# A change to a kernel

A Trainium2 kernel in raw Bass. Each change is traced through the code before it is run; then its result is given, and at the end why.

## The inputs

From the reference program:

~~~python
D_MODEL = 1024
BATCH = 1
SEQ = 256
DEPTH = 2
D_MIX = D_MODEL
D_CONV = D_MIX // 4
D_LRU = D_MIX // 4
D_ATTN = D_MIX // 2
CONV_KERNEL = 31
LRU_HEADS = 4
LRU_HEAD_DIM = D_LRU // LRU_HEADS
LRU_CONV = 4
LRU_C = 8.0
HEAD_DIM = 64
N_Q_HEADS = D_ATTN // HEAD_DIM
N_KV_HEADS = 2
GQA_REP = N_Q_HEADS // N_KV_HEADS
KV_DIM = N_KV_HEADS * HEAD_DIM
WINDOW = 128
BLOCK = 128
REL_BUCKETS = 32
REL_MAX_DIST = 128
D_FF = 2816
ALPHA = (2.0 * DEPTH) ** 0.25
BETA = (8.0 * DEPTH) ** -0.25
LN_EPS = 1e-5
D_IN = 2 * D_CONV + 2 * D_LRU + D_ATTN + 2 * KV_DIM
DEPTH_2 = 1
GRID_W = 64
CTX_LEN = 256
ATT_HEADS = 8
ATT_KV_HEADS = 2
ATT_GROUPS = ATT_HEADS // ATT_KV_HEADS
ATT_DIM = ATT_HEADS * HEAD_DIM
KV_DIM_2 = ATT_KV_HEADS * HEAD_DIM
ROPE_BASE = 10000.0
ATT_SCALE = HEAD_DIM ** -0.5
NEG_INF = -1e30
RWKV_HEADS = 8
RWKV_DIM = RWKV_HEADS * HEAD_DIM
DECAY_LORA = 64
ICL_LORA = 64
GATE_LORA = 128
GN_EPS = 64e-5
N_EXPERTS = 32
TOP_K = 4
D_EXPERT = D_MODEL
SWIGLU_LIMIT = 7.0
def setup_inputs(seed=0):
    out = dict(first_inputs(seed))
    for name, value in second_inputs(seed + 1).items():
        if name != "x":
            out[name + "_2"] = value
    return out
def setup_inputs(seed=0):
    import zlib
    import numpy as np
    out = dict(_drawn_inputs(seed))
    spreads = {}
    factors = {'conv_dw_b': 3.121,
     'conv_ln_b': 4.797,
     'lru_ba': 6.479,
     'lru_bx': 8.0,
     'attn_sinks': 8.0,
     'g_post_ffn_2': 4.015,
     'att_sinks_2': 8.0,
     'w2_f_2': 3.088,
     'ln_x_b_2': 3.653,
     'b_router_2': 2.857,
     'b_gate_up_2': 8.0,
     'b_down_2': 8.0}
    for name, (base, spread) in spreads.items():
        noise = np.random.default_rng([zlib.crc32(name.encode()), seed]).standard_normal(out[name].shape)
        drawn = base * np.exp(spread * noise) if base else spread * noise
        out[name] = jnp.asarray(drawn.astype(out[name].dtype))
    for name, factor in factors.items():
        out[name] = (out[name] * factor).astype(out[name].dtype)
    return out
~~~

## The kernel

This version passes the check below. Parts that the changes do not touch are left out, as marked.

~~~python
from contextlib import ExitStack
import math
import numpy as np
import concourse.bass as bass
from concourse import mybir
F32 = mybir.dt.float32
BF16 = mybir.dt.bfloat16
I32 = mybir.dt.int32
ALU = mybir.AluOpType
ACT = mybir.ActivationFunctionType
AX = mybir.AxisListType
P = 128
T = 256
D = 1024
KD = D // P
# ... lines 16 to 38 left out
NSEQ = 2
# ... lines 40 to 64 left out
KEPT = 3
X_PARTS = ((0, 4), (4, KD))
Y_PARTS = {1: ((0, D),), 0: ((0, D // 2), (D // 2, D))}
KEPT_AT = UP0 + AGAIN
UP_AT = KEPT_AT + KEPT
# ... lines 70 to 77 left out
    at, out = 0, {}
# ... lines 79 to 97 left out
def steps(*names):
    return {name: n + 1 for n, name in enumerate(names)}
def constants():
# ... lines 101 to 107 left out
        at, n = CON[name]
# ... lines 109 to 139 left out
    put("iota", np.broadcast_to(np.where(slot < CAP, slot, 1e9), (P, P)))
# ... lines 141 to 155 left out
def bass_two_blocks(nc, weights, vectors, consts, x_t, ctx_t, moe_bias, out, stop=99):
    ctx = ExitStack()
    with ctx:
        def sb(name, shape, dt=F32):
            return ctx.enter_context(nc.sbuf_tensor(name, shape, dt))
        def sem(name):
            return ctx.enter_context(nc.semaphore(name))
        ps = ctx.enter_context(nc.psum_tensor("ps", [P, 8, 512], F32))
        ring = sb("ring", [P, RING, BLK])
        vec = sb("vec", [P, NVEC])
        con = sb("con", [P, NCON])
        X = sb("X", [P, KD, T])
# ... lines 168 to 173 stand in the diff
        def C(name):
            at, m = CON[name]
            return con[:, at:at + m]
        ident = C("ident")
        def area(start, *shape):
            n = int(np.prod(shape))
            a = arena[:, start:start + n]
            if len(shape) == 1:
                return a, start + n
            names = "abcd"[:len(shape)]
            return a.rearrange("p (" + " ".join(names) + ") -> p " + " ".join(names),
                               **{k: s for k, s in zip(names[1:], shape[1:])}), start + n
        o = 0
        XH, o = area(o, 2, D)
# ... lines 188 to 225 left out
        HTT, _ = area(4096, FCH, 2, T)
        SIL = [area(at, 2, P)[0] for at in (9758, 10044)]
        HTK = [area(at, 2, P)[0] for at in (10303, 10562)]
        S1, _ = area(10818, 4, P)
        S2, _ = area(11330, 4, P)
        S3X, _ = area(28788, 4, P)
        S4, _ = area(29300, 4, P)
        U2, _ = area(11842, T)
        U3, _ = area(29812, T)
        U4T, _ = area(30068, T)
        HS, _ = area(26260, 2, 4 * P)
        XR, _ = area(27284, 4, P)
        NB, _ = area(27796, 1)
        P1T, _ = area(2048, T)
        US, _ = area(2048, 512)
        U4, _ = area(2560, 512)
        P1K, _ = area(3072, 512)
        P7K, _ = area(3584, 512)
        HSQ_C, _ = area(LAST_T, KD, T)
        HC, _ = area(12288, KD, T)
        HX, _ = area(28308, KD, T)
        HSQ, _ = area(8192, KD, T)
        SH, _ = area(0, 15, NSEQ, T)
        ZS, _ = area(14336, ZSLOTS, T + 2)
        G, _ = area(15932, 16, T)
# ... lines 251 to 256 left out
        VK, o = area(o, 4, P)
        assert o <= 24124
# ... lines 259 to 267 stand in the diff
        NM2, SS2 = SM[:, 232:240], SM[:, 240:248]
        MX = SM[:, 248:256]
        ES2 = SM[:, 256:264]
        DN2 = SM[:, 264:272]
        SK2 = SM[:, 272:280]
        NONE = SM[:, 280:536]
        Z0, Z0B = SM[:, 536:551], SM[:, 551:566]
        AT, o = area(o, 4, T)
        RS, o = area(o, NSEQ, T)
        S2s = [area(8192, 4, 4 * P)[0], area(26260, 4, 4 * P)[0]]
        P2, _ = area(12288, 4, 4, P)
        KK, _ = area(8192, 4, 8 * CH)
        BF, _ = area(10240, 4, 8 * CH)
        LL, _ = area(12288, 4, 8 * CH)
# ... lines 282 to 288 left out
        AR, _ = area(20028, 4, 8, 2, CH)
        KF, _ = area(26260, 4, 8 * CH)
        Y, _ = area(28308, 4, T)
        UVS = (area(29332, 8, CH)[0], area(29844, 8, CH)[0])
        WW0, _ = area(7680, 4, CH)
        U0, _ = area(7936, 4, CH)
        STT, _ = area(26004, 4, CH)
# ... lines 296 to 301 left out
        MG, _ = area(0, KD, T)
# ... lines 303 to 316 left out
        YO, _ = area(20028, 4, T)
        YQ, _ = area(21052, 4, T)
        YB, _ = area(22076, 4, T)
        HT, _ = area(2048, 2, D)
        XT, _ = area(4096, 2, D)
# ... lines 322 to 334 left out
        HB12 = area(2048, 2 * D)[0].bitcast(BF16)
        HB3 = take(D).bitcast(BF16)
# ... lines 337 to 342 left out
        WG, CB = take(KD, EXPERTS), take(EXPERTS)
        assert o <= 25748
# ... lines 345 to 353 stand in the diff
        MS, SD2, RD2 = (SM[:, at:at + 4].rearrange("p (n w) -> p n w", n=2) for at in (566, 570, 574))
        ON = area(25748, P)[0].bitcast(BF16).rearrange("p (n s) -> p n s", n=2)
# ... lines 356 to 358 left out
        HTF, _ = area(20028, 2, D)
        XE, _ = area(17980, KD * P)
        AC, _ = area(19004, D)
        TG, _ = area(30356, 512)
        AT_, _ = area(0, D)
        YBE, _ = area(1024, D)
# ... lines 365 to 370 left out
        BR, _ = area(26260, 3 * D)
        T3a, _ = area(29332, 3 * D // 2)
        T3 = T3a[:, :].bitcast(BF16)
        B3a, _ = area(14336, 3 * D // 2)
        B3 = B3a[:, :].bitcast(BF16)
        IOTA = {False: C("iota"), True: C("bucket")}
# ... lines 377 to 385 left out
        block_used = sem("block_used")
# ... lines 387 to 416 left out
        EX_STEP = steps("a", "r", "inverse", "a_ctx", "inverse_ctx", "inverse_x", "a_x", "r_x")
        up_gated = sem("up_gated")
        m_done, mt_ready, bk_done, bk_ready, vm_ready = (sem(n) for n in ("m_done", "mt_ready", "bk_done", "bk_ready", "vm_ready"))
        ec_ready, w_done, w_ready, d_done, xz_ready, z_first = (sem(n) for n in ("ec_ready", "w_done", "w_ready", "d_done", "xz_ready", "z_first"))
        dt_done, xt_ready = sem("dt_done"), sem("xt_ready")
# ... lines 422 to 428 stand in the diff
        onehot_ready, gather_done, xe_ready = sem("onehot_ready"), sem("gather_done"), sem("xe_ready")
        xs_ready, xs_turned = sem("xs_ready"), sem("xs_turned")
        selg_ready, seld_ready, clipped, sigm_ready, glu_done = (sem(n) for n in ("selg_ready", "seld_ready", "clipped", "sigm_ready", "glu_done"))
        comb_done, comb_read, pt_turned, pte_ready = (sem(n) for n in ("comb_done", "comb_read", "pt_turned", "pte_ready"))
# ... lines 433 to 445 stand in the diff
             "y_inverse", "y_scaled", "rw_ready", "wg_ready", "first_chosen", "turn_ready", "to_ready",
# ... lines 447 to 507 left out
        def outputs(B):
            return 4 * (B // 8) + max(0, B % 8 - 3)
# ... lines 510 to 554 left out
        def _(sp):
            for first, end in X_PARTS:
                cols = slice(first * BLK // KD, end * BLK // KD)
                sp.dma_start(X[:, first:end, :], x_t[:, first:end, :]).then_inc(x_loaded if end == KD else first_part, 16)
                sp.dma_start(ring[:, 0, cols], weights[0, :, cols]).then_inc(slot_loaded[0] if end == KD else first_part, 16)
            sp.dma_start(ring[:, 1, :], weights[1, :, :]).then_inc(slot_loaded[1], 16)
            for s in range(2, 4):
                sp.dma_start(ring[:, s, :], weights[STORED[s], :, :]).then_inc(slot_loaded[s], 16)
            sp.dma_start(con[:, 0:con_slot], consts[:, 0:con_slot]).then_inc(con_loaded, 16)
            for s in range(4, RING):
                sp.dma_start(ring[:, s, :], weights[STORED[s], :, :]).then_inc(slot_loaded[s], 16)
            sp.dma_start(vec[:, :], vectors).then_inc(vec_loaded, 16)
            sp.dma_start(con[:, con_slot:], consts[:, con_slot:]).then_inc(vec_loaded, 16)
            def ordered(first, end):
                for b in range(first, end):
                    if b in HELD:
                        continue
                    sp.wait_ge(block_used, b - RING + 1)
                    stored = STORED[b] if b < KEPT_AT else b - UP_AT + UP0 if b < SPARE_AT else b - RW_AT + UP0 + UP_BLOCKS // 2
                    sp.dma_start(ring[:, b % RING, :], weights[stored, :, :]).then_inc(slot_loaded[b % RING], 16)
            def expert_block(who, j, s):
                at = 0
                for part in SLOTS[s]:
                    n = part.shape[1]
                    sp.dma_start(part, weights[who * EXPERT_BLOCKS + (MOE0 + j), :, at:at + n]).then_inc(slot_of(s), 16)
                    at += n
# ... lines 581 to 589 stand in the diff
                expert_block(0, j, j)
            expert_block(1, 1, 13)
            sp.wait_ge(mg_half, 2)
            expert_block(0, 11, 11)
            for j in range(2, RING):
                sp.wait_ge(block_used, MOE_AT + j - RING + 1)
                expert_block(0, j, j)
            for j in range(7, 9):
                sp.wait_ge(f_tok, j - 4)
                expert_block(0, j, j)
            sp.wait_ge(mask_ready, 2)
            sp.wait_ge(pe_step, PE_STEP["pos_done"])
            expert_block(1, 2, 14)
            for j in range(3, EXPERT_BLOCKS):
                g = EXPERT_BLOCKS + j
                sp.wait_ge(block_used, MOE_AT + g - SLOT_COUNT + 1)
                expert_block(1, j, g % SLOT_COUNT)
            sp.wait_ge(dve_step, DVE_STEP["turns_kept"])
            with sp.Fori(0, LAPS) as K:
                for i in range(GROUP):
                    who = chosen(K * GROUP + (FIRST + i))
                    for j in range(EXPERT_BLOCKS):
# ... lines 612 to 617 stand in the diff
                    who = chosen(E)
                    for j in range(EXPERT_BLOCKS):
                        sp.wait_ge(block_used, E * EXPERT_BLOCKS + (MOE_AT + j + 1 - EXPERT_BLOCKS))
                        expert_block(who, j, (EXPERTS * EXPERT_BLOCKS + j) % SLOT_COUNT)
            parts = [(n, first, end) for n in (1, 0) for first, end in Y_PARTS[n]]
            for step, (n, first, end) in zip(("y_half1", "y_half0", "y_rest0"), parts):
                sp.wait_ge(dve_step, DVE_STEP[step])
                sp.dma_start(out[:, n * D + first:n * D + end], YT[:, n, first:end]).then_inc(out_stored, 16)
            sp.wait_ge(out_stored, 16 * len(parts))
        @block.gpsimd
        def _(pool):
            pool.wait_ge(dve_step, DVE_STEP["rv_ready"])
            pool.wait_ge(block_used, FFN_AT[0] + 2 * FCH)
            pool.dma_start(rel_scratch, RV[0:HEADS, :].unsqueeze(1).broadcast_to([HEADS, P, 384])).then_inc(rv_stored, 16)
            pool.wait_ge(rv_stored, 16)
            for h in range(HEADS):
                band = bass.AP(rel_scratch.tensor, h * P * 384 + 127, [[383, P], [1, 256]])
                own = bass.AP(rel_scratch.tensor, h * P * 384 + 127 + P, [[383, P], [1, P]])
# ... lines 636 to 639 left out
            def keys_scaled(half):
                pool.wait_ge(dve_step, DVE_STEP["ahead_done"])
# ... lines 642 to 647 left out
            for Q in range(PAIRS):
                level = C(("level_f", "level_b")[Q // 4]).rearrange("p (n e) -> p n e", n=6)
                for n in range(1, 6):
                    if n == 3 and Q in (3, 4):
                        keys_scaled(Q - 3)
                    for x in range(2):
# ... lines 654 to 659 left out
                        nc.gpsimd.tensor_tensor(EBS[x][:, edge_slot(Q, n), :, :], edges_of(Q, x)[:, :, :],
                                                level[:, n, :].unsqueeze(1).broadcast_to([P, 4, CH]), ALU.mult).then_inc(edge_cut, 1)
# ... lines 662 to 668 stand in the diff
            mm = nc.tensor.matmul
            def loaded(b):
# ... lines 671 to 686 left out
            def ffn(n, base):
# ... lines 688 to 694 left out
                def first_chunk():
# ... lines 696 to 699 left out
                    for h, which, first, end in turns:
# ... lines 701 to 714 left out
                        if h and end == KD:
                            last.then_inc(block_used, 1)
                        elif which:
                            last.then_inc(prod_done, 1)
                def product(q, left, right):
                    for k in range(4):
                        last = mm(ps[:, bank[q], 0:T], left[:, k, :], right[:, :, k, :], start=(k == 0), stop=(k == 3))
                    if q == 3:
                        last.then_inc(block_used, 2)
                    elif q in (1, 2, 6, 7):
                        last.then_inc(prod_done, 1)
                def turn_hidden(j, h):
# ... lines 727 to 729 left out
                    if j == 2 and h == 0 and n == 0:
                        pe.wait_ge(dve_step, DVE_STEP["rv_ready"])
# ... lines 732 to 734 left out
                def chunk(j):
# ... lines 736 to 745 left out
                    if j == 1:
                        pe.wait_ge(con_loaded, 16)
                        if n == 3:
                            pe.wait_ge(act_step, ACT_STEP["ctx_std"])
# ... lines 750 to 763 left out
                    if j == 2 and n == 0:
                        pe.wait_ge(vec_loaded, 32)
                        pe.wait_ge(ht_ready, 4)
                        mm(ps[0:HEADS, 4, 0:P], V("rel_bias", 0, HEADS)[0:32, :], C("bucket")[0:32, :],
                           start=True, stop=True).then_inc(pe_step, 1)
# ... lines 769 to 951 left out
            def second():
# ... lines 953 to 994 left out
                def up(br, src, b, first, end, bank):
                    blk = (UP_AT, RW_AT)[br] + b
                    if first == 0:
                        loaded(blk)
                        if br == 0 and b:
                            pe.wait_ge(vm_ready, len(CHUNKS))
                    w = W(blk, 4)
                    for i in range(first, end):
                        dd, k = divmod(i, 4)
                        dt = 4 * b + dd
                        last = mm(ps[:, bank + dd // 2, (dt % 2) * T:(dt % 2 + 1) * T], w[:, k, dd * P:(dd + 1) * P], src[:, k, :], start=(k == 0), stop=(k == 3))
                    if end == 16:
                        last.then_inc(block_used, 1)
# ... lines 1008 to 1162 left out
                def state_output(B):
# ... lines 1164 to 1171 left out
                    if with_output(B):
# ... lines 1173 to 1175 left out
                        last.then_inc(y_done, 1)
# ... lines 1177 to 1208 left out
                for Q in range(PAIRS):
# ... lines 1210 to 1224 left out
                    if Q == 0:
                        pe.wait_ge(tile_done, len(CTX_BLOCKS) + len(X_BLOCKS))
                        pe.sem_inc(block_used, 1)
# ... lines 1228 to 1262 left out
                up(0, AT, 0, 0, 2, 6)
                state_inward(B)
                up(0, AT, 0, 2, 5, 6)
                solved(B)
                turned_keys_values(B + 1)
                up(0, AT, 0, 5, 9, 6)
                state_output(B)
                up(0, AT, 0, 9, 14, 6)
                values_inward(B + 1)
                up(0, AT, 0, 14, 16, 6)
# ... lines 1273 to 1315 stand in the diff
                        for hp in range(2):
# ... lines 1317 to 1331 stand in the diff
                    pe.wait_ge(x_tok, x_part(n, end))
                    for k in range(first, end):
                        last = nc.tensor.transpose(ps[:, 4 + 2 * n + k // 4, (k % 4) * P:(k % 4 + 1) * P], XT[:, n, k * P:(k + 1) * P], ident)
# ... lines 1335 to 1341 left out
                def keep_clock(bank, count):
                    for i in range(count):
                        mm(ps[:, bank, P:2 * P], ident, ident, start=True, stop=True, skip_group_check=True)
                pe.wait_ge(act_step, ACT_STEP["tok_copied"])
                for n in range(2):
                    for kq in range(2):
                        if n == 0:
                            pe.wait_ge(mg_half, kq + 1)
                        for b in range(OUT_BLOCKS):
# ... lines 1351 to 1355 left out
                            if n and kq:
                                last.then_inc(block_used, 1)
                        if n and kq == 0:
                            features_across(0, 0, KD)
                    if n == 0:
                        last.then_inc(out_done, 1)
                pe.wait_ge(dve_step, DVE_STEP["wg_ready"])
                for k in range(KD):
                    last = mm(ps[:, 1, 96:96 + EXPERTS], ADA[:, 24 + k:25 + k, 1].broadcast_to([P, P]), wr[:, k, :], start=(k == 0), stop=(k == KD - 1))
                last.then_inc(pe_step, 1)
# ... lines 1366 to 1388 stand in the diff
                mm(counts, C("ones"), MK[:, 1, :], start=False, stop=True, skip_group_check=True).then_inc(pe_step, 1)
                def gather(E, i, wide):
                    if isinstance(E, int) and E + i == 0:
                        pe.wait_ge(dve_step, DVE_STEP["first_chosen"])
# ... lines 1393 to 1414 left out
                def across(E, i, wide):
# ... lines 1416 to 1420 left out
                    else:
                        pe.sem_inc(xs_turned, 1)
# ... lines 1423 to 1438 left out
                def turns_across():
                    pe.wait_ge(dve_step, DVE_STEP["turn_ready"])
# ... lines 1441 to 1445 left out
                    last.then_inc(pe_step, 1)
                def turns_placed():
                    pe.wait_ge(dve_step, DVE_STEP["to_ready"])
                    pe.wait_ge(act_step, ACT_STEP["tt_ready"])
# ... lines 1450 to 1453 left out
                    mm(ps[0:96, 4, 5 * TURNS:6 * TURNS], C("pick"), TO[:, :], start=True, stop=True).then_inc(pe_step, 1)
                def expert(E, i, wide=False, after=False, ahead=False, extra=False):
                    first = isinstance(E, int) and E + i == 0
                    late = not (first or wide or extra)
                    def products(bank, stationary, chooser, column, block, between=None, biased=None):
# ... lines 1459 to 1465 left out
                        for kq in range(2):
                            pairs = [(k, half) for half in range(2) for k in range(4)] if wide else [(k, half) for k in range(4) for half in range(2)]
                            for k, half in pairs:
# ... lines 1469 to 1475 left out
                                if k == 3:
                                    last.then_inc(block_used, 1)
# ... lines 1478 to 1517 left out
                    for q in range(8 if wide else 4):
                        last = nc.tensor.transpose(ps[:, (6 if wide else 4) + q // 4, (q % 4) * P:(q % 4 + 1) * P], AC[:, q * P:(q + 1) * P], ident)
# ... lines 1520 to 1529 left out
                    pe.wait_ge(seld_ready, E + (i + 1))
# ... lines 1531 to 1537 stand in the diff
                expert(0, 1)
                for i in range(FIRST, EXPERTS):
# ... lines 1540 to 1561 left out
        def _(act):
            A = nc.scalar.activation
            def first_constants():
# ... lines 1565 to 1568 left out
                act.wait_ge(act_step, ACT_STEP["lam_abs"])
                A(LT[:, 1, :], LT[:, 0, :], ACT.Exp, scale=-1.0).then_inc(act_step, 1)
                act.wait_ge(act_step, ACT_STEP["lam_exp"])
            def ffn(n, base):
                def silu(j, h):
                    if j == 0:
                        if h == 0:
                            act.wait_ge(prod_done, made(n, 1, 0))
                        else:
                            act.wait_ge(block_used, base + 2)
# ... lines 1579 to 1596 left out
                if n == 3:
                    act.wait_ge(pe_step, PE_STEP["ctx_ms"])
# ... lines 1599 to 1614 left out
            def ada_rows(m):
                act.wait_ge(block_used, ADA_AT[m] + ADA_PART[m])
# ... lines 1617 to 1694 left out
            def second():
# ... lines 1696 to 1819 left out
                act.wait_ge(pe_step, PE_STEP["kk_sum"])
# ... lines 1821 to 1832 left out
                act.wait_ge(block_used, KEPT_AT - RING + 1)
# ... lines 1834 to 1838 left out
                act.wait_ge(block_used, KEPT_AT - RING + 2)
# ... lines 1840 to 1854 left out
                def values(B):
                    act.wait_ge(bk_done, B + 1)
                    if B > 1:
                        act.wait_ge(s_done, states(B - 2))
                        if with_output(B - 2):
                            act.wait_ge(y_done, outputs(B - 2))
# ... lines 1861 to 1910 left out
                        totals_later(Q // 4)
                B = len(CHUNKS) - 2
# ... lines 1913 to 1937 stand in the diff
                act.wait_ge(bias_cut, 3)
                A(T3[0:96, :], BR[0:96, :], ACT.Copy).then_inc(bias_cut, 1)
# ... lines 1940 to 1943 left out
            def moe():
                def root(n, which, bias):
                    A(SD2[:, n, which:which + 1], MS[:, n, which:which + 1], ACT.Sqrt, bias=bias, scale=1.0 / D).then_inc(std_done, 1)
# ... lines 1947 to 1951 left out
                dump, eps = GR[:, :], EPS2[:, 1:2]
                act.wait_ge(out_done, 1)
# ... lines 1954 to 1965 left out
                act.wait_ge(block_used, OUT_AT + OUT_BLOCKS // 2)
                squared(ps[:, 2, :], dump[:, 0:512], PART2[:, 0:1])
                act.wait_ge(ms_ready, 3)
                A(PART2[:, 1:2], PART2[:, 0:1], ACT.Identity, scale=1.0 / D, bias=eps).then_inc(ms_ready, 1)
                act.wait_ge(block_used, OUT_AT + OUT_BLOCKS)
# ... lines 1971 to 1976 left out
                A(PART2[:, 3:4], PART2[:, 2:3], ACT.Identity, scale=1.0 / D, bias=eps).then_inc(ms_ready, 1)
                features_copied(1, 4, KD)
# ... lines 1979 to 1986 stand in the diff
                    act.wait_ge(gather_done, E + (i + 1))
# ... lines 1988 to 1991 left out
                def across(E, i, wide):
                    act.wait_ge(xs_turned, E + (i + 1))
                    if wide:
                        act.wait_ge(xs_ready, E + (i + 1))
                        act.sem_inc(xe_ready, 1)
                    else:
                        A(XE[:, 0:512], ps[:, 3, :], ACT.Copy).then_inc(xe_ready, 1)
                def expert(E, i, wide=False, ahead=False, extra=False):
                    n = 512 if wide else 256
                    kept = (PTEB if parted(E, i) else PTES)[1 if extra else i % 2]
                    for c in range(2):
                        act.wait_ge(clipped, E * 2 + (2 * i + c + 1))
                        act.wait_ge(glu_done, E * 2 + (2 * i + c + 1))
                        A(SGM[:, 0:n], TG[:, 0:n], ACT.Sigmoid, scale=1.702).then_inc(sigm_ready, 1)
# ... lines 2006 to 2020 left out
                    act.wait_ge(block_used, E * EXPERT_BLOCKS + (MOE_AT + (i + 1) * EXPERT_BLOCKS))
# ... lines 2022 to 2034 left out
                act.wait_ge(pe_step, PE_STEP["turn_done"])
# ... lines 2036 to 2049 left out
                for q, n in enumerate((1, 0)):
# ... lines 2051 to 2053 left out
                    A(SS[:, 2 + n:3 + n], SS[:, n:n + 1], ACT.Sqrt, bias=EPS2[:, 1:2], scale=1.0 / D).then_inc(act_step, 1)
# ... lines 2055 to 2064 left out
        def _(dve):
            v = nc.vector
            chain = [0]
            def link(ins):
                chain[0] += 1
                ins.then_inc(dve_chain, 1)
                dve.wait_ge(dve_chain, chain[0])
            acc8 = ps[:, 0:4, :].rearrange("p b (a t) -> p (b a) t", a=2)
            def decay_and_bias():
                dve.wait_ge(act_step, ACT_STEP["lam_exp"])
# ... lines 2075 to 2094 left out
            def ffn(n, base):
# ... lines 2096 to 2120 left out
                def hidden(j, h):
                    dve.wait_ge(silu_ready, token_half(n, j, h))
                    if j:
                        dve.wait_ge(ht_done, token_half(n, j - 1, h))
                        up = ct[:, h, :, 1 - gate_up(base + 2 * j)[1], :]
                    else:
                        up = ps[:, (5, bank[7])[h], T:2 * T].rearrange("p (l e) -> p l e", l=2)
# ... lines 2128 to 2285 left out
            def mixer(l):
# ... lines 2287 to 2336 left out
                dve.sem_inc(lru_in, 1)
# ... lines 2338 to 2342 left out
                dve.sem_inc(conv_ready, 1)
# ... lines 2344 to 2356 left out
                v.tensor_tensor(CV[:, :, :], CV[:, :, :], ST[:, 2, 0:T].unsqueeze(1).broadcast_to([P, 2, T]), ALU.subtract).then_inc(cc_ready, 1)
                dve.wait_ge(cstd_ready, l + 1)
                link(v.reciprocal(ST[:, 3, 0:T], ST[:, 1, 0:T]))
                v.tensor_tensor(CV[:, :, :], CV[:, :, :], ST[:, 3, 0:T].unsqueeze(1).broadcast_to([P, 2, T]), ALU.mult).then_inc(cnorm_ready, 1)
# ... lines 2361 to 2371 left out
            def context_scales():
# ... lines 2373 to 2376 left out
                dve.wait_ge(act_step, ACT_STEP["ctx_std"])
                link(v.reciprocal(RS[:, 0, :], RS[:, 0, :]))
            def context_normed():
                normed(HC, HC, 0)
                dve.sem_inc(dve_step, 1)
# ... lines 2382 to 2390 left out
            def second():
# ... lines 2392 to 2423 left out
                dve.wait_ge(act_step, ACT_STEP["h_std"])
# ... lines 2425 to 2428 left out
                dve.sem_inc(dve_step, 1)
# ... lines 2430 to 2433 left out
                adaptive(16, 48)
# ... lines 2435 to 2440 stand in the diff
                    v.tensor_tensor(dst, ps[:, t // 2, (t % 2) * T:(t % 2 + 1) * T], C("sin"), ALU.mult)
                    link(v.tensor_tensor(src, src, C("cos"), ALU.mult))
# ... lines 2443 to 2460 left out
                for t in range(4):
                    last = v.tensor_scalar(KK[:, t, :], SH[:, 4 + t, :, :].rearrange("p s t -> p (s t)"), V("k_k", t), None, ALU.mult)
                last.then_inc(dve_step, 1)
                shift(20, 5)
                dve.wait_ge(act_step, ACT_STEP["kk_std"])
# ... lines 2466 to 2468 left out
                dve.sem_inc(dve_step, 1)
# ... lines 2470 to 2500 left out
                dve.sem_inc(st_ready, 1)
                def gated(b):
                    dve.wait_ge(block_used, UP_AT + b + 1)
                    g = G[:, 4 * b:4 * b + 4, :].rearrange("p (b a) t -> p b (a t)", a=2)
                    v.tensor_tensor(g, g, ps[:, 6 - 4 * b:8 - 4 * b, :], ALU.mult).then_inc(up_gated, 1)
                def decayed(t):
                    link(v.tensor_tensor_scan(LL1[t][:, ::-1], RESET[:, :, :].rearrange("p c e -> p (c e)"), KF1[:, t, ::-1], 0.0, ALU.mult, ALU.add))
                def ahead(t, n):
                    if n == 1:
                        if t == 0:
                            dve.wait_ge(block_used, KEPT_AT + 2 - RING + 1)
# ... lines 2512 to 2522 left out
                    elif n == 5:
                        v.tensor_tensor(KS[:, t, :], KS[:, t, :], KF1[:, t, T:2 * T], ALU.add)
                        link(v.tensor_tensor(BF1[:, t, :], BF1[:, t, :], KK[:, t, :], ALU.mult))
                        if t == 3:
                            dve.sem_inc(dve_step, 1)
# ... lines 2528 to 2599 left out
                def state(B):
                    x, c = B % 2, CHUNKS[B]
                    dve.wait_ge(s_done, states(B))
                    if B in (8, 12):
                        dve.wait_ge(act_step, ACT_STEP[("pc_ctx", "pc_x")[B // 4 - 2]])
                    new = STS[1 - x]
                    link(v.tensor_tensor(new[:, :, :], STS[x][:, :, :], ps[:, 4, 256:512].rearrange("p (a b) -> p a b", a=4), ALU.add))
                    v.tensor_tensor(new[:, :, :], new[:, :, :], PC[:, :, c].unsqueeze(2).broadcast_to([P, 4, CH]), ALU.mult).then_inc(st_ready, 1)
                def output(B):
                    dve.wait_ge(y_done, outputs(B))
# ... lines 2610 to 2615 left out
                def chunk_end(B):
# ... lines 2617 to 2620 left out
                    if not with_state(B):
                        dve.wait_ge(y_read, outputs(B))
                        if B < 8:
                            dve.sem_inc(st_ready, 1)
                            link(v.memset(STT[:, :, :], 0.0))
                            dve.sem_inc(st_ready, 1)
                        else:
                            link(v.tensor_copy(YO[:, :, :], Y[:, :, :]))
                            dve.sem_inc(st_ready, 1)
# ... lines 2630 to 2675 left out
                for x in range(2):
                    last_turned(PAIRS - 1, x)
# ... lines 2678 to 2684 stand in the diff
                last.then_inc(dve_step, 1)
                dve.wait_ge(pe_step, PE_STEP["y_mean"])
                y2 = YO[:, :, :].rearrange("p (b a) t -> p b (a t)", b=2)
                link(v.tensor_tensor(y2, y2, ps[:, 0:2, :], ALU.subtract))
                dve.sem_inc(dve_step, 1)
                dve.wait_ge(pe_step, PE_STEP["rb_sum"])
                link(v.tensor_tensor(YB[:, :, :], SH[:, 8:12, 1, :], ps[:, 4:6, :].rearrange("p b (a t) -> p (b a) t", a=2), ALU.mult))
                gate = ps[:, 6:8, :].rearrange("p b (a t) -> p (b a) t", a=2)
                dve.wait_ge(pe_step, PE_STEP["gl_done"])
                for t in range(4):
                    v.scalar_tensor_tensor(out=YB[:, t, :], in0=YB[:, t, :], scalar=V("ln_x_b", t), in1=gate[:, t, :], op0=ALU.add, op1=ALU.mult)
                dve.wait_ge(act_step, ACT_STEP["y_std"])
                v.reciprocal(YQ[:, 1, 0:16], YQ[:, 0, 0:16]).then_inc(dve_step, 1)
                for t in range(4):
                    last = v.scalar_tensor_tensor(out=YO[:, t, :], in0=YO[:, t, :], scalar=V("ln_x_w", t), in1=gate[:, t, :], op0=ALU.mult, op1=ALU.mult)
                link(last)
                dve.wait_ge(pe_step, PE_STEP["y_back"])
# ... lines 2702 to 2707 stand in the diff
                    dve.wait_ge(block_used, RW_AT + 1 + b)
                    g = G[:, 8 + 4 * b:12 + 4 * b, :]
                    link(v.tensor_tensor(g.rearrange("p (b a) t -> p b (a t)", a=2), g.rearrange("p (b a) t -> p b (a t)", a=2), ps[:, 4 + 2 * b:6 + 2 * b, :], ALU.mult))
                    v.tensor_tensor(MG[:, 4 * b:4 * b + 4, :], G[:, 4 * b:4 * b + 4, :], g, ALU.add).then_inc(mg_half, 1)
# ... lines 2712 to 2718 left out
            def moe():
                ones = C("ones")[:, 0:EXPERTS]
# ... lines 2721 to 2733 left out
                def norms(n):
# ... lines 2735 to 2742 left out
                    v.tensor_tensor(HTF[:, n, :], XT[:, n, :], GFR, ALU.mult).then_inc(f_tok, 1)
# ... lines 2744 to 2746 left out
                def shifted_tokens(n):
                    dve.wait_ge(f_tok, 1 + 2 * n)
                    v.scalar_tensor_tensor(out=HTF[:, n, :], in0=HTF[:, n, :], scalar=RD2[:, n, 1:2], in1=SHR, op0=ALU.mult, op1=ALU.add).then_inc(f_tok, 1)
# ... lines 2750 to 2774 left out
                def select(dst, chosen, done):
                    v.tensor_scalar(dst[0:96, :], C("ones")[0:96, :], chosen, None, ALU.mult).then_inc(done, 1)
# ... lines 2777 to 2786 left out
                def turns_counted():
# ... lines 2788 to 2821 left out
                    dve.wait_ge(act_step, ACT_STEP["lg_exp"])
# ... lines 2823 to 2828 left out
                def turns_read():
                    dve.wait_ge(pe_step, PE_STEP["place_done"])
# ... lines 2831 to 2837 left out
                    dve.sem_inc(dve_step, 1)
                def expert(E, i, wide=False, ahead=False, extra=False):
# ... lines 2840 to 2844 left out
                    dve.wait_ge(block_used, used)
                    select(SELD, C("pick")[0:96, 0:1] if first else PICK[0:96, column(E, i)], seld_ready)
                    for c in range(2):
                        dve.wait_ge(block_used, E * EXPERT_BLOCKS + (MOE_AT + i * EXPERT_BLOCKS + 4 * c + 4))
# ... lines 2849 to 2875 left out
                    if parted(E, i):
                        output_cut(i)
# ... lines 2878 to 2884 stand in the diff
                shifted_tokens(0)
                v.tensor_copy(ident_b, ident)
# ... lines 2887 to 2889 left out
                dve.wait_ge(pe_step, PE_STEP["cb_done"])
# ... lines 2891 to 2894 left out
                dve.wait_ge(pe_step, PE_STEP["rank_done"])
                ranked(0).then_inc(dve_step, 1)
                shifted_tokens(1)
                dve.wait_ge(pe_step, PE_STEP["pos_done"])
# ... lines 2899 to 2902 left out
                dve.wait_ge(pe_step, PE_STEP["turn_done"])
                v.tensor_tensor(TO[:, :], ps[:, 3, 0:TURNS], C("iota")[:, 0:TURNS], ALU.is_equal).then_inc(dve_step, 1)
# ... lines 2905 to 2914 left out
                        add_expert(extra + EXPERTS, 0, n, y_all)
                with dve.Else():
# ... lines 2917 to 2923 stand in the diff
                    link(v.reciprocal(SS[:, 4 + n:5 + n], SS[:, 2 + n:3 + n]))
                    if n:
# ... lines 2926 to 2963 left out
        at, n = VEC[name]
# ... lines 2965 to 2989 left out
    at = 0
# ... lines 2991 to 3048 left out
        at = MOE0 + e * EXPERT_BLOCKS
# ... lines 3050 to 3070 left out
~~~

## The check

Each version is built for the chip and then run in the instruction-level simulator with its race detector on. The run must end, and the outputs must be finite and agree with the reference within bounds. A version can fail by a data race, a semaphore race, a deadlock, NaN or inf, wrong values, a read of memory that it has not written, or a refusal by the build. The simulator fills memory that was never written with NaN and refuses most reads of bytes that still belong to an earlier tile.

## Change 1, to the kernel above

~~~diff
--- before.py
+++ after.py
@@ -168,6 +168,7 @@
         EPS2 = sb("EPS2", [P, 4])
         arena = sb("arena", [P, 30868])
         rel_scratch = nc.dram_tensor("rel_scratch", [HEADS, P, 384], F32, kind="Internal").ap()
+        row_scratch = nc.dram_tensor("row_scratch", [4 * KD, P], F32, kind="Internal").ap()
         def V(name, i=0, n=None):
             at, m = VEC[name]
             return vec[:, at + i:at + i + (1 if n is None else n)]
@@ -259,9 +260,8 @@
         SM, o = area(24124, 600)
         ADA = SM[:, 0:96].rearrange("p (c s) -> p c s", s=2)
         GS = SM[:, 112:128].rearrange("p (k s) -> p k s", s=2)
-        GF = SM[:, 128:136]
-        GP = SM[:, 136:144]
-        GQ = SM[:, 144:152]
+        GP, GF, GH, GQ = (SM[:, at:at + KD] for at in (112, 120, 128, 136))
+        ROWS = SM[:, 112:144]
         PC = SM[:, 152:184].rearrange("p (t c) -> p t c", t=4)
         TOT = SM[:, 184:216].rearrange("p (t c) -> p t c", t=4)
         M2 = SM[:, 216:232].rearrange("p (h a) -> p h a", a=2)
@@ -345,9 +345,9 @@
         YT, _ = area(20028, 2, D)
         GR, _ = area(23100, D)
         TT, _ = area(22076, 4, P)
-        GPR, _ = area(10240, D)
-        GFR, _ = area(11264, D)
-        SHR, _ = area(12288, D)
+        ROW3, _ = area(10240, 3 * D)
+        GPR, GFR, SHR = (ROW3[:, r * D:(r + 1) * D] for r in range(3))
+        ROWT = area(30356, P)[0][0:4 * KD, :]
         TMP, _ = area(13312, D)
         FT, _ = area(17980, KD, T)
         PART2 = SM[:, 578:582]
@@ -422,7 +422,7 @@
         u0_done, u0_ready, uu_done, uu_ready = (sem(n) for n in ("u0_done", "u0_ready", "uu_done", "uu_ready"))
         s_done, st_ready, y_done, y_read = sem("s_done"), sem("st_ready"), sem("y_done"), sem("y_read")
         bias_in, bias_cut, b3_ready = sem("bias_in"), sem("bias_cut"), sem("b3_ready")
-        row_done, row_copied, mg_half, out_done = (sem(n) for n in ("row_done", "row_copied", "mg_half", "out_done"))
+        rows_stored, rows_loaded, mg_half, out_done = (sem(n) for n in ("rows_stored", "rows_loaded", "mg_half", "out_done"))
         ms_ready, std_done, x_tok, f_tok, ft_done, ft_copied = (sem(n) for n in ("ms_ready", "std_done", "x_tok", "f_tok", "ft_done", "ft_copied"))
         lg_done, lg_shift, mask_ready = (sem(n) for n in ("lg_done", "lg_shift", "mask_ready"))
         ht_cut, yb_cut = sem("ht_cut"), sem("yb_cut")
@@ -433,13 +433,13 @@
         act_turned, actt_ready, yb_ready = sem("act_turned"), sem("actt_ready"), sem("yb_ready")
         out_stored = sem("out_stored")
         pe_step = sem("pe_step")
-        PE_STEP = steps("rel_ready", "ctx_ms", "h_ms", "rot_done", "vk_done", "kk_sum", "y_mean", "rb_sum", "gl_done",
-             "y_var", "y_back", "cb_done", "rank_done", "pos_done", "turn_done", "place_done")
+        PE_STEP = steps("rel_ready", "ctx_ms", "h_ms", "rot_done", "vk_done", "kk_sum", "rows_turned", "gl_done", "y_mean", "rb_sum",
+             "y_var", "y_back", "x_turned", "cb_done", "rank_done", "pos_done", "turn_done", "place_done")
         pool_step = sem("pool_step")
         POOL_STEP = steps("keys_ctx", "keys_x", "y_rows")
         act_step = sem("act_step")
         ACT_STEP = steps("silc_ready", "lam_abs", "lam_exp", "ctx_sq", "ctx_std", "h_sq", "h_std", "vk_copied", "tanh_ready", "kk_sq", "kk_std", "pc_ctx", "pc_x",
-             "gl_ready", "y_sq", "y_std",
+             "gl_ready", "rows_kept", "y_sq", "y_std",
              "tok_copied", "lg_exp", "tt_ready", "y_root1", "y_root0")
         dve_step = sem("dve_step")
         DVE_STEP = steps("res_ready", "rv_ready", "pads_ready", "hc_ready", "h_ready", "rot_read", "kk_raw", "kk_used", "ahead_done", "rb_ready", "y_centred",
@@ -581,9 +581,13 @@
             def chosen(E):
                 return sp.value_load(WHO[0:1, bass.ds(E, 1)], min_val=0, max_val=EXPERTS - 1)
             ordered(RING, OUT_AT + 2)
+            sp.wait_ge(act_step, ACT_STEP["rows_kept"])
+            sp.dma_start(row_scratch, ROWT).then_inc(rows_stored, 16)
             sp.wait_ge(st_ready, 18)
             expert_block(0, 6, 6)
             expert_block(1, 0, 12)
+            sp.wait_ge(rows_stored, 16)
+            sp.dma_start(ROW3, bass.AP(row_scratch.tensor, 0, [[0, P], [1, 3 * D]])).then_inc(rows_loaded, 16)
             ordered(OUT_AT + 2, MOE_AT + 2)
             sp.wait_ge(b3_ready, 1)
             for j in range(9, 11):
@@ -612,6 +616,7 @@
                         g = (FIRST + i) * EXPERT_BLOCKS + j
                         sp.wait_ge(block_used, K * (GROUP * EXPERT_BLOCKS) + (MOE_AT + g - SLOT_COUNT + 1))
                         expert_block(who, j, g % SLOT_COUNT)
+            sp.dma_start(GR, bass.AP(row_scratch.tensor, 3 * D, [[0, P], [1, D]])).then_inc(rows_loaded, 16)
             extra = sp.value_load(FLAG[0:1, 0:1], min_val=0, max_val=EXTRA - 1)
             with sp.If(extra > 0):
                 with sp.Fori(EXPERTS, extra + EXPERTS) as E:
@@ -662,7 +667,7 @@
             pool.wait_ge(st_ready, 18)
             pool.dma_start(BR[0:96, :], moe_bias).then_inc(bias_in, 16)
             pool.wait_ge(y_all, 1)
-            pool.wait_ge(row_copied, 4)
+            pool.wait_ge(rows_loaded, 32)
             nc.gpsimd.tensor_tensor(HT[:, 1, :], YT[:, 1, :], GR[:, :], ALU.mult).then_inc(pool_step, 1)
         @block.tensor
         def _(pe):
@@ -1273,43 +1278,38 @@
                 state_inward(B + 1)
                 up(0, AT, 1, 0, 4, 2)
                 solved(B + 1)
+                mm(ps[0:4 * KD, 4, 0:P], ROWS, ident, start=True, stop=True).then_inc(pe_step, 1)
                 up(0, AT, 1, 4, 8, 2)
                 state_output(B + 1)
-                up(0, AT, 1, 8, 16, 2)
-                pe.wait_ge(y_done, outputs(B + 1))
-                pe.wait_ge(block_used, UP_AT + 2)
-                pe.sem_inc(block_used, 1)
-                def row_across(row, first, end):
-                    for k in range(first, end):
-                        last = mm(ps[:, 2 + k // 4, (k % 4) * P:(k % 4 + 1) * P], row[:, k:k + 1].broadcast_to([P, P]), ident, start=True, stop=True)
-                    return last
                 def x_across(n):
                     for k in range(KD):
                         last = nc.tensor.transpose(ps[:, 2 * n + k // 4, (k % 4) * P:(k % 4 + 1) * P], X[:, k, n * P:(n + 1) * P], ident)
                     return last
-                pe.wait_ge(up_gated, 2)
-                row_across(GP, 0, KD).then_inc(row_done, 1)
+                hm = C("heads_mean")
+                pe.wait_ge(act_step, ACT_STEP["gl_ready"])
+                pe.wait_ge(up_gated, 1)
+                for t in range(4):
+                    last = mm(ps[:, 6 + t // 2, (t % 2) * T:(t % 2 + 1) * T], V("g2", t * P, P), SH[:, 14, 1, :], start=True, stop=True)
+                last.then_inc(pe_step, 1)
                 pe.wait_ge(st_ready, 18)
-                hm = C("heads_mean")
                 for t in range(4):
                     last = mm(ps[:, t // 2, (t % 2) * T:(t % 2 + 1) * T], hm, YO[:, t, :], start=True, stop=True)
                 last.then_inc(pe_step, 1)
+                pe.wait_ge(act_step, ACT_STEP["rows_kept"])
                 pe.wait_ge(dve_step, DVE_STEP["rb_ready"])
                 for t in range(4):
                     last = mm(ps[:, 4 + t // 2, (t % 2) * T:(t % 2 + 1) * T], C("heads_sum"), YB[:, t, :], start=True, stop=True)
                 last.then_inc(pe_step, 1)
-                pe.wait_ge(act_step, ACT_STEP["gl_ready"])
-                for t in range(4):
-                    last = mm(ps[:, 6 + t // 2, (t % 2) * T:(t % 2 + 1) * T], V("g2", t * P, P), SH[:, 14, 1, :], start=True, stop=True)
-                last.then_inc(pe_step, 1)
-                pe.wait_ge(row_copied, 1)
-                row_across(GF, 0, 4)
+                up(0, AT, 1, 8, 12, 2)
                 pe.wait_ge(act_step, ACT_STEP["y_sq"])
                 for n in range(2):
                     for t in range(4):
                         last = mm(ps[:, 0, n * 8 + 2 * t:n * 8 + 2 * t + 2], YQ[:, t, n * P:(n + 1) * P], hm[:, 0:P:64], start=True, stop=True)
                 last.then_inc(pe_step, 1)
-                row_across(GF, 4, KD).then_inc(row_done, 1)
+                up(0, AT, 1, 12, 16, 2)
+                pe.wait_ge(y_done, outputs(B + 1))
+                pe.wait_ge(block_used, UP_AT + 2)
+                pe.sem_inc(block_used, 1)
                 pe.wait_ge(dve_step, DVE_STEP["y_inverse"])
                 for t in range(4):
                     for n in range(2):
@@ -1317,15 +1317,13 @@
                             at = n * 8 + 2 * t + hp
                             last = mm(ps[two(hp), t // 2, (t % 2) * T + n * P:(t % 2) * T + (n + 1) * P], YQ[:, 1, at:at + 1].broadcast_to([P, 64]), ident, start=True, stop=True)
                 last.then_inc(pe_step, 1)
-                pe.wait_ge(row_copied, 2)
-                row_across(ADA[:, 24:32, 1], 0, KD).then_inc(row_done, 1)
                 pe.wait_ge(dve_step, DVE_STEP["y_scaled"])
                 x_across(0)
-                pe.wait_ge(row_copied, 3)
-                x_across(1).then_inc(row_done, 1)
                 pe.wait_ge(dve_step, DVE_STEP["rw_ready"])
-                for b in range(2):
-                    up(1, YO, b, 0, 16, 4 + 2 * b)
+                up(1, YO, 0, 0, 16, 4)
+                pe.wait_ge(up_gated, 2)
+                x_across(1).then_inc(pe_step, 1)
+                up(1, YO, 1, 0, 16, 6)
             def moe():
                 wr = V("w_router", 0, KD * EXPERTS).rearrange("p (k e) -> p k e", k=KD)
                 def features_across(n, first, end):
@@ -1366,23 +1364,19 @@
                 router(0, 0, KD)
                 rank = ps[:, 3, 0:EXPERTS]
                 total, counts = (ps[:, 1, q * EXPERTS:(q + 1) * EXPERTS] for q in (1, 2))
-                def scale_row(first, end):
-                    for k in range(first, end):
-                        last = mm(ps[:, 4 + k // 4, (k % 4) * P:(k % 4 + 1) * P], GQ[:, k:k + 1].broadcast_to([P, P]), ident, start=True, stop=True)
-                    return last
                 pe.wait_ge(ft_copied, 1)
                 features_across(1, 0, 4)
-                scale_row(0, 1)
+                keep_clock(4, 1)
                 features_across(1, 4, KD)
-                scale_row(1, 3)
+                keep_clock(4, 2)
                 router(1, 0, 4)
-                scale_row(3, 4)
+                keep_clock(4, 1)
                 router(1, 4, KD)
                 pe.wait_ge(mask_ready, 1)
                 mm(rank, C("before"), MK[:, 0, :], start=True, stop=True, skip_group_check=True)
                 mm(total, C("ones"), MK[:, 0, :], start=True, stop=False, skip_group_check=True)
                 mm(counts, C("ones"), MK[:, 0, :], start=False, stop=False, skip_group_check=True).then_inc(pe_step, 1)
-                scale_row(4, KD).then_inc(row_done, 1)
+                keep_clock(4, 4)
                 keep_clock(0, 4)
                 pe.wait_ge(mask_ready, 2)
                 mm(total, C("before"), MK[:, 1, :], start=False, stop=True, skip_group_check=True)
@@ -1531,7 +1525,6 @@
                     products(4 if wide else 5, hidden, SELD, 2048, 8, None, turned)
                 pe.wait_ge(b3_ready, 1)
                 keep_clock(0, 6)
-                pe.wait_ge(row_copied, 4)
                 gather(0, 0, False)
                 across(0, 0, False)
                 expert(0, 0)
@@ -1913,25 +1906,20 @@
                 inward(B)
                 solved(B)
                 values(B + 1)
+                A(SH[:, 14, 1, :], SH[:, 14, 1, :], ACT.Sigmoid).then_inc(act_step, 1)
                 inward(B + 1)
                 solved(B + 1)
-                A(SH[:, 14, 1, :], SH[:, 14, 1, :], ACT.Sigmoid).then_inc(act_step, 1)
+                act.wait_ge(pe_step, PE_STEP["rows_turned"])
+                A(ROWT, ps[0:4 * KD, 4, 0:P], ACT.Copy).then_inc(act_step, 1)
                 A(MS[:, 0, 0:1], EPS2[:, 2:3], ACT.Sqrt)
-                def row_kept(r):
-                    act.wait_ge(row_done, r + 1)
-                    A((GPR, GFR, SHR)[r][:, :].rearrange("p (b n) -> p b n", b=2), ps[:, 2:4, :], ACT.Copy).then_inc(row_copied, 1)
-                act.wait_ge(st_ready, 18)
-                row_kept(0)
                 act.wait_ge(dve_step, DVE_STEP["y_centred"])
                 A(YQ[:, :, :], YO[:, :, :], ACT.Square).then_inc(act_step, 1)
                 act.wait_ge(pe_step, PE_STEP["y_var"])
                 A(YQ[:, 0, 0:16], ps[:, 0, 0:16], ACT.Sqrt, bias=EPS2[:, 2:3]).then_inc(act_step, 1)
-                row_kept(1)
-                row_kept(2)
                 act.wait_ge(bias_in, 16)
+                act.wait_ge(rows_stored, 16)
                 A(T3[0:96, :], BR[0:96, :], ACT.Copy).then_inc(bias_cut, 1)
-                act.wait_ge(row_done, 4)
-                act.wait_ge(dve_step, DVE_STEP["rw_ready"])
+                act.wait_ge(pe_step, PE_STEP["x_turned"])
                 A(XT[:, :, :].rearrange("p n d -> p (n d)"), ps[:, 0:4, :].rearrange("p b n -> p (b n)"), ACT.Copy).then_inc(act_step, 1)
                 act.wait_ge(bias_cut, 1)
                 A(B3[0:32, :], T3[0:32, :], ACT.Copy).then_inc(bias_cut, 1)
@@ -1979,8 +1967,6 @@
                 squared(XT[:, 1, 512:D], dump[:, 0:512], MS[:, 1, 1:2])
                 act.wait_ge(ms_ready, 8)
                 root(1, 1, PART2[:, 3:4])
-                act.wait_ge(row_done, 5)
-                A(GR[:, :].rearrange("p (b n) -> p b n", b=2), ps[:, 4:6, :], ACT.Copy).then_inc(row_copied, 1)
                 act.wait_ge(lg_shift, 2)
                 A(EX[:, :, :], EX[:, :, :], ACT.Exp).then_inc(act_step, 1)
                 def tokens(E, i, wide):
@@ -2435,6 +2421,7 @@
                 link(v.tensor_tensor(GP, ADA[:, 16:24, 1], V("g_post_mix", 0, 8), ALU.mult))
                 link(v.scalar_tensor_tensor(out=GF, in0=ADA[:, 32:40, 1], scalar=1.0, in1=V("g_pre_ffn", 0, 8), op0=ALU.add, op1=ALU.mult))
                 link(v.tensor_tensor(GQ, ADA[:, 40:48, 1], V("g_post_ffn", 0, 8), ALU.mult))
+                link(v.tensor_copy(GH, ADA[:, 24:32, 1]))
                 dve.wait_ge(pe_step, PE_STEP["rot_done"])
                 for t in range(5):
                     src, dst = (QA[:, t, :], QR[:, t, :]) if t < 4 else (KA[:, 1, :], KR[:, 1, :])
@@ -2678,7 +2665,6 @@
                 chunk_end(B)
                 gated(0)
                 chunk_end(B + 1)
-                gated(1)
                 dve.wait_ge(st_ready, 18)
                 for t in range(4):
                     last = v.scalar_tensor_tensor(out=YB[:, t, :], in0=r4[:, t, :], scalar=V("r_k", t), in1=KS[:, t, :], op0=ALU.mult, op1=ALU.mult)
@@ -2702,6 +2688,7 @@
                 v.tensor_tensor(y2, y2, ps[:, 0:2, :], ALU.mult).then_inc(dve_step, 1)
                 dve.wait_ge(dve_step, DVE_STEP["y_scaled"])
                 v.tensor_tensor(YO[:, :, :], YO[:, :, :], YB[:, :, :], ALU.add).then_inc(dve_step, 1)
+                gated(1)
                 v.tensor_copy(C("bucket")[:, 0:CAP], C("iota")[:, 0:CAP])
                 v.tensor_scalar(C("bucket")[:, CAP:P], C("iota")[:, 0:CAP], 1.0 * CAP, None, ALU.add)
                 for b in range(2):
@@ -2878,7 +2865,7 @@
                 dve.wait_ge(act_step, ACT_STEP["tok_copied"])
                 dve.sem_inc(glu_done, 1)
                 select(SELG, C("pick")[0:96, 0:1], selg_ready)
-                dve.wait_ge(row_copied, 3)
+                dve.wait_ge(rows_loaded, 16)
                 v.tensor_tensor(WG[:, :, :], V("w_router", 0, KD * EXPERTS).rearrange("p (k e) -> p k e", k=KD), GF[:, :].unsqueeze(2).broadcast_to([P, KD, EXPERTS]), ALU.mult).then_inc(dve_step, 1)
                 norms(0)
                 normed_tokens(0)
@@ -2917,7 +2904,7 @@
                     for n in (1, 0):
                         add_expert(EXPERTS, 0, n, y_all)
                 dve.wait_ge(y_all, 2)
-                dve.wait_ge(row_copied, 4)
+                dve.wait_ge(rows_loaded, 32)
                 v.scalar_tensor_tensor(out=HT[:, 0, :], in0=YT[:, 0, :], scalar=1.0, in1=GR[:, :], op0=ALU.mult, op1=ALU.mult)
                 for n in (1, 0):
                     dve.wait_ge(act_step, ACT_STEP["y_root%d" % n])
~~~

### Trace

1. Hunks in order.
- New DRAM tensor `row_scratch` [32, 128].
- `GP, GF, GH, GQ` move to `SM` 112/120/128/136, with `ROWS` covering 112:144.
- `GPR/GFR/SHR` become slices of `ROW3` (arena 10240..13312); `ROWT` sits at 30356..30484, partitions 0..31.
- `row_done`, `row_copied` become `rows_stored`, `rows_loaded`. The step lists gain `rows_turned`, `x_turned` and `rows_kept`, and `gl_done` moves earlier.
- SP stores `ROWT`, loads `ROW3`, and loads `GR` after the lap loop. Pool and DVE wait `rows_loaded` 32.
- PE: one matmul into bank 4; `gl` moves ahead of `y_mean`; `up(0, AT, 1, ...)` is spread out; `x_across(1)` moves between the two `up(1, ...)`. In `moe`, `scale_row` becomes `keep_clock(4, ...)`.
- ACT: sigmoid earlier, `ROWT` copy, `row_kept` gone. DVE: `GH` copy, `gated(1)` after the `YO` sum.

2. Row layout. `mm(ps[0:4 * KD, 4, 0:P], ROWS, ident)` takes stationary [128, 32] and moving [128, 128], giving out[j, p] = ROWS[p, j]. Stored as [32, 128], flat element j*128+p is column j. Row 0 (j=0..7) is `GP`, row 1 `GF`, row 2 `GH` = `ADA[:, 24:32, 1]`, row 3 `GQ`. The load `[[0, P], [1, 3 * D]]` thus puts feature k*128+p of `GP` in `GPR`, `GF` in `GFR`, `GH` in `SHR`; offset 3*D gives `GQ` in `GR`. The old code put the same vectors there. The values agree.

3. Does the new `SM` placement collide? `GS` is 112:128 and now aliases `GP` and `GF`. The DVE writes `GP` after `adaptive(16, 48)`, which comes after the `dve.sem_inc(dve_step, 1)` following the wait on `h_std`. The printed context use, `context_normed`, is earlier in `DVE_STEP` order (`hc_ready`, then `h_ready`). The body of `normed` is left out, but the scaling by `GS` belongs before `h_ready`, and no later write to `GS` is printed. `GH` reads `ADA` after `adaptive`, and is linked. PE has since waited on later `dve_step` values, so `ROWS` is written before it is read.

4. Step counts. PE issues rows_turned, gl_done, y_mean, rb_sum, y_var, y_back, then x_turned on `x_across(1)`, then cb_done in `moe`: the list's order. ACT issues sigmoid (gl_ready), `ROWT` copy (rows_kept), Square, Sqrt, then `XT` (tok_copied): also the list's order. The sigmoid and its reader are tied by `pe.wait_ge(act_step, ACT_STEP["gl_ready"])`.

5. PSUM bank 4. `ps[0:32, 4, 0:128]` is written after `solved(B + 1)`. The DVE's printed chunk read there is `ps[:, 4, 256:512]` in `state(B)`, and its result feeds `state_inward(B + 1)` through `st_ready`, so that read has ended. ACT copies after `rows_turned`; `rb_sum` overwrites banks 4 and 5 only after `pe.wait_ge(act_step, ACT_STEP["rows_kept"])`. Between them stands `state_output(B + 1)`, whose body is left out. The last chunk has no state (`if not with_state(B)`), so only its output bank matters, and that bank is not printed. A collision here stays possible but unshown.

6. Other banks.
- `gl` writes 6, 7 after `up_gated` 1; `gated(0)` reads `ps[:, 6:8]`. Closed.
- `up(0, AT, 1, ...)` writes 2, 3 in four printed parts (0-4, 4-8, 8-12, 12-16), each `dd` whole, so no group is cut. `gated(1)` reads 2, 3 after `block_used` UP_AT+2.
- `x_across(1)` writes 2, 3 after `pe.wait_ge(up_gated, 2)`.
- `x_across(0)` writes 0, 1 after `y_scaled`, as the DVE's multiply reads them.
- `up(1, YO, 0)` uses 4, 5 and `up(1, YO, 1)` uses 6, 7. The DVE's reads of rb and `gate` precede `rw_ready`.
- ACT's `XT` copy reads 0..3 after `x_turned`, while PE is on 6, 7.
Bank order holds.

7. Does `gated(1)` after `rw_ready` form a cycle? PE finishes up block 1 before waiting for `y_inverse`, does its own `sem_inc`, reaches `rw_ready`, runs `up(1, YO, 0)`, then waits `up_gated` 2. The DVE signals rw_ready first, and then `gated(1)` needs only UP_AT+2, already reached. No cycle. `block_used` still rises block 1, `sem_inc`, then RW blocks. For b=1 the DVE rereads `G[:, 4:8]` after RW_AT+2, which PE raises only after `up_gated` 2, so the same-engine read after write is covered by a semaphore.

8. SP liveness. `wait rows_kept` follows `ordered(RING, OUT_AT + 2)`. Its largest wait is OUT_AT+2-RING; the constants are left out. The matmul behind `rows_kept` needs block 1 of `UP_AT` loaded (for `i` from 0), which `ordered` issues earlier. If that wait needed UP_AT+2, SP would merely reach the store after PE, and PE's chain to the end of up block 1 needs rows_kept from ACT, not SP. SP next needs `st_ready` 18 and its own store. ACT's wait for `rows_stored` precedes `tok_copied`, and nothing SP needs before then comes from there. No loop.

9. `ROWT` memory. 30356..30484 lies past `UVS` (ends 30356 with CH=64) and `HX` (ends 30356); `T3` (29332..30868) and later `TG` overlap it. ACT writes `T3` after `act.wait_ge(rows_stored, 16)`. The full 16 means the data has landed, as the Trainium skill states on its DMA page. Closed on printed areas.

10. `ROW3` memory. SP writes 10240..13312 after `st_ready` 18. Old `GPR` was also written at that point, but 11264..13312 came later, after `y_var`, and of it 12288..13312 after `y_back` too. Who still reads there? Of the printed tenants, `BF`, `LL` and `P2` belong to chunks or attention; `st_ready` 18 follows `y_read` for the last output, so chunk matmuls are over. The DVE's `YB` from `r4` and `KS` does run after 18; the address of `KS` is left out, so an overlap is neither shown nor excluded.

11. `rows_loaded` at 16: could the `GR` load's increments meet it? `GR` is issued after `turns_kept`, which the DVE reaches only after `dve.wait_ge(rows_loaded, 16)`. So the first DMA is complete before the second starts. `GR` is outside the `Fori`, once, total 32. ACT's `dump` writes to `GR` feed the norms before `turns_kept`, so they are ordered ahead.

12. `AT` lives longer: 24724..25748 is read until up block 1 ends, before `x_turned`; `tok_copied` and the `WG` write come after. `XT` over `SH` slots 8..11: the DVE read ends before `rw_ready`, which `x_turned` implies. `keep_clock(4, ...)` sits after `ft_copied` 1, where `scale_row` used banks 4 and 5. The removed `row_copied` 4 wait guarded only ACT's read of banks 4 and 5, which is gone.

13. Weighing. No printed line gives a fault. The riskiest new access is the bank 4 row product and its copy, closed against the following `rb_sum` by the `rows_kept` wait; the remaining doubts are the unseen output bank and the place of `KS`. The forecast is a pass.

Verdict before the run: it passes the check (chance of passing: 75 in 100).

### Result

The version passed the check. It also gave the right result on a Trainium2 chip.

## Why change 1 passed

A near version failed with a data race:

~~~text
RaceCondition: Single-core race (core 0)
WRITE(arena) without proper synchronization with prior op READ(arena) that updates rows_stored to 16, but this WRITE only waited on rows_stored >= 0. The prior op is SDMA packets on HWDGE queue of SP (qSPDynamicHW) engines 0,1,2,3,4,5,6,7,8,9,10,11,12,13,14,15 (#215 on engine 0).
Prior Instruction I-471 :  SP DMACopy wait:S[act_step]>=15 out=[dt.float32@row_scratch_set:[[128, 32], [1, 128]]] in=[dt.float32@arena_set+30356:[[30868, 32], [1, 128]]] queue=qSPDynamicHW mode=Copy oob_is_err=True cce_op=AluOpType.bypass single_packet=False ant_dge_precooked=True  update:S[rows_stored]+=16
[cut]
~~~

From that version to this one:

~~~diff
--- before.py
+++ after.py
@@ -1918,4 +1918,5 @@
                 A(YQ[:, 0, 0:16], ps[:, 0, 0:16], ACT.Sqrt, bias=EPS2[:, 2:3]).then_inc(act_step, 1)
                 act.wait_ge(bias_in, 16)
+                act.wait_ge(rows_stored, 16)
                 A(T3[0:96, :], BR[0:96, :], ACT.Copy).then_inc(bias_cut, 1)
                 act.wait_ge(pe_step, PE_STEP["x_turned"])
~~~

The easiest place to break is `ROWT`. It covers arena 30356..30484 on partitions 0..31, and `T3` (29332..30868, written on partitions 0..95) includes all of it. SP's `sp.dma_start(row_scratch, ROWT).then_inc(rows_stored, 16)` reads it in the background. ACT, which filled `ROWT`, later writes `T3[0:96, :]`. `act.wait_ge(bias_in, 16)` counts only Pool's bias DMA and says nothing of SP's store.

`act.wait_ge(rows_stored, 16)` closes this. The rule, from the Trainium skill's DMA page, is that only the full increment of 16 shows that a DMA has landed, hence that its source has been read.

The near version lacks just that line. Its message names SP's store I-471, reading `arena_set+30356` over 32 rows after `S[act_step]>=15`, which is `rows_kept`. It names a later WRITE(arena) that waited on `rows_stored >= 0`. The writer is cut off; the added line sits directly before the `T3` copy, so that copy is likely the writer.

SP's `sp.wait_ge(rows_stored, 16)` also orders the store before the load of `ROW3` from `row_scratch`.

The trace in hindsight. The forecast was right. Step 9 decided it: it found `T3` over `ROWT` and closed the pair with `act.wait_ge(rows_stored, 16)`, the line the near version lacked. Step 13, however, ranked the bank 4 product as riskiest.

Steps 5 and 10 left doubts on unprinted lines, the bank of `state_output` and the address of `KS`; the simulator and chip runs showed no failure from either. Step 3 judged the use of `GS` from the order of `DVE_STEP`, with the body of `normed` left out. Step 11 put the `dump` writes before `turns_kept` without a quoted line. Those unseen lines remain unread.

To carry over. When a change stages data in a scratch area and sends it out by DMA, find every later tenant of those bytes and check that its writer is ordered after that DMA's read of them, as by a wait for the full count of that DMA's own semaphore, the writer's own wait or one that it is ordered after; here a wait on `bias_in`, another DMA's count, did not serve.
